# A change to a kernel

A Trainium2 kernel in Tile. Each change is traced through the code before it is run; then its result is given, and at the end why.

## The inputs

From the reference program:

~~~python
D_MODEL = 1024
BATCH = 1
SEQ = 256
DEPTH = 2
CHUNK = 64
MEM_LEN = 256
Q_BLOCK = 128
N_MIXERS = 2
DA_HEADS = 6
DA_HEAD_DIM = 64
DA_WIDTH = DA_HEADS * 2 * DA_HEAD_DIM
HG_HEADS = 6
HG_KEY_DIM = 128
HG_VAL_DIM = 128
HG_KEY_WIDTH = HG_HEADS * HG_KEY_DIM
HG_VAL_WIDTH = HG_HEADS * HG_VAL_DIM
MEM_HEADS = 4
MEM_HEAD_DIM = 64
MEM_WIDTH = MEM_HEADS * MEM_HEAD_DIM
MIX_WIDTH = DA_WIDTH + MEM_WIDTH
D_FF_DENSE = 2816
N_EXPERTS = 8
TOP_K = 2
D_FF_EXPERT = 3584
EPS = 1e-6
MASK_VALUE = -1e30
N_A = (DEPTH + 1) // 2
N_B = DEPTH // 2
kernel_name = "hybrid_diffattn_hgrn2_moe_trunk"
F32 = jnp.float32
_drawn_inputs = setup_inputs
def setup_inputs(seed: int = 0) -> dict:
    key = jax.random.key(seed)
    ks = iter(jax.random.split(key, 40))
    D = D_MODEL
    res = (2.0 * DEPTH) ** -0.5
    def nrm(shape, scale):
        return jax.random.normal(next(ks), shape, F32) * scale
    def gain(shape):
        return 1.0 + 0.02 * jax.random.normal(next(ks), shape, F32)
    return {
        "x": nrm((BATCH, SEQ, D), 1.0),
        "mem": nrm((BATCH, MEM_LEN, D), 1.0),
        "a_norm_mix": gain((N_A, D)),
        "a_w_in": nrm((N_A, D, 3 * DA_WIDTH + MEM_WIDTH), D ** -0.5),
        "a_lam_q1": nrm((N_A, DA_HEAD_DIM), 0.1),
        "a_lam_k1": nrm((N_A, DA_HEAD_DIM), 0.1),
        "a_lam_q2": nrm((N_A, DA_HEAD_DIM), 0.1),
        "a_lam_k2": nrm((N_A, DA_HEAD_DIM), 0.1),
        "a_subln": gain((N_A, 2 * DA_HEAD_DIM)),
        "a_mem_norm": gain((N_A, D)),
        "a_w_mem_kv": nrm((N_A, D, 2 * MEM_WIDTH), D ** -0.5),
        "a_w_out": nrm((N_A, MIX_WIDTH, D), MIX_WIDTH ** -0.5 * res),
        "b_norm_mix": gain((N_B, D)),
        "b_w_in": nrm((N_B, D, 2 * HG_KEY_WIDTH + 2 * HG_VAL_WIDTH + MEM_WIDTH), D ** -0.5),
        "b_lb_logits": nrm((N_B, HG_KEY_WIDTH), 0.5),
        "b_out_norm": gain((N_B, HG_VAL_DIM)),
        "b_mem_norm": gain((N_B, D)),
        "b_w_mem_kv": nrm((N_B, D, 2 * MEM_WIDTH), D ** -0.5),
        "b_w_out": nrm((N_B, HG_VAL_WIDTH + MEM_WIDTH, D), (HG_VAL_WIDTH + MEM_WIDTH) ** -0.5 * res),
        "dense_norm": gain((N_A, D)),
        "dense_w_gate_up": nrm((N_A, D, 2 * D_FF_DENSE), D ** -0.5),
        "dense_w_down": nrm((N_A, D_FF_DENSE, D), D_FF_DENSE ** -0.5 * res),
        "moe_norm": gain((N_B, D)),
        "moe_router": nrm((N_B, D, N_EXPERTS), D ** -0.5),
        "moe_w_gate_up": nrm((N_B, N_EXPERTS, D, 2 * D_FF_EXPERT), D ** -0.5),
        "moe_w_down": nrm((N_B, N_EXPERTS, D_FF_EXPERT, D), D_FF_EXPERT ** -0.5 * res),
        "final_norm": gain((D,)),
    }
def setup_inputs(seed=0):
    import zlib
    import numpy as np
    out = dict(_drawn_inputs(seed))
    spreads = {}
    factors = {'a_lam_k1': 3.43,
     'a_lam_q2': 3.707,
     'a_subln': 7.065,
     'a_mem_norm': 8.0,
     'b_norm_mix': 4.832,
     'b_out_norm': 24.296,
     'b_mem_norm': 27.337,
     'dense_norm': 4.795,
     'moe_norm': 11.164,
     'final_norm': 7.884}
    for name, (base, spread) in spreads.items():
        noise = np.random.default_rng([zlib.crc32(name.encode()), seed]).standard_normal(out[name].shape)
        drawn = base * np.exp(spread * noise) if base else spread * noise
        out[name] = __import__('jax').numpy.asarray(drawn.astype(out[name].dtype))
    for name, factor in factors.items():
        out[name] = (out[name] * factor).astype(out[name].dtype)
    return out
~~~

## The kernel

This version passes the check below. Parts that the changes do not touch are left out, as marked.

~~~python
import math
from contextlib import ExitStack, contextmanager
import numpy as np
import concourse.bass as bass
import concourse.tile as tile
from concourse import mybir
from concourse._compat import with_exitstack
from concourse.engine_type import EngineType
F32 = mybir.dt.float32
F32R = mybir.dt.float32r
I32 = mybir.dt.int32
AF = mybir.ActivationFunctionType
ALU = mybir.AluOpType
AX = mybir.AxisListType
P = 128
# ... lines 16 to 20 left out
DW = 768
# ... lines 22 to 24 left out
NE = 8
FFE = 3584
NJ = FFE // 512
# ... lines 28 to 37 left out
R_SUB, R_ON, R_LAM, R_END = 0, 128, 256, 512
G_A, G_AM, G_D, G_B, G_BM, G_MO, G_COLS = range(7)
RAW, RAW2, HL = 4, 5, 3
SB = 3
LINE = 64
NT = 10 + 4 + 4 + 33 + 13 + 4
def _consts():
    c = np.zeros((P, C_END), np.float32)
    i = np.arange(P)
    c[:, C_ID:C_ID + P] = np.eye(P)
    c[:, C_UP:C_UP + P] = i[:, None] < i[None, :]
    c[:, C_ONE:C_ONE + P] = 1.0
    c[:, C_IOTA:C_IOTA + P] = i[None, :] + 1
    t = np.zeros((P, T_END), np.float32)
    k = np.arange(S)
    for off, q0, nk in ((0, 0, 128), (128, 128, 256)):
        q = q0 + i
        d = np.abs(q[:, None] - k[None, :nk]).astype(np.float32)
        t[:, off:off + nk] = np.where(k[None, :nk] // 64 <= q[:, None] // 64, d, BIG)
    u = np.zeros((P, 9, P), np.float32)
    msk = np.zeros((P, 2, 7, 64), np.int32)
    for l in range(8):
        b = 1 << l
        for tl in range(1 + (l == 7)):
            for col in range(P):
                g = tl * P + col
                mid = g // (2 * b) * (2 * b) + b
                tau = tl * P + i
                if g >= mid:
                    u[:, l + tl, col] = (tau >= mid) & (tau <= g)
                else:
                    u[:, l + tl, col] = (tau > g) & (tau < mid)
        if l < 7:
            n = np.arange(64)
            near = i[:, None] // (2 * b) == n[None, :] // b
            msk[:, 0, l] = near & (i[:, None] % (2 * b) < b)
            msk[:, 1, l] = near & (i[:, None] % (2 * b) >= b)
    return c, t, u.reshape(P, 9 * P), msk.reshape(P, 14 * 64)
def _kb(w, c0, n=256):
    return w[:, c0:c0 + n].reshape(KB, P, n).transpose(1, 0, 2)
def _stream(i):
# ... lines 79 to 84 stand in the diff
        add(_kb(aw, 256 * t))
        add(_kb(aw, 768 + 256 * t))
    add(_kb(aw, 1536))
    add(_kb(aw, 2304))
    for t in range(2):
        add(_kb(kv[0], 256 * t))
    for c0 in (1792, 2048):
        add(_kb(aw, c0))
    for t in range(2):
        add(_kb(kv[1], 256 * t))
    for t in range(4):
        add(_kb(i["a_w_out"][0], 256 * t))
    gu, dn = i["dense_w_gate_up"][0], i["dense_w_down"][0]
    for f in range(FFD // 256):
        add(_kb(gu, 256 * f))
        add(_kb(gu, FFD + 256 * f))
# ... lines 101 to 108 stand in the diff
    units = [(e, j) for e in range(NE) for j in range(NJ)]
    def down(e, j):
        for h in range(2):
            add(dn[e, 512 * j:512 * j + 512, 512 * h:512 * h + 512].reshape(4, P, 512).transpose(1, 0, 2))
    for e, j in units:
        for base in (0, FFE):
            for h in range(2):
                add(gu[e, 512 * h:512 * h + 512, base + 512 * j:base + 512 * j + 512].reshape(4, P, 512).transpose(1, 0, 2))
        down(e, j)
    return np.stack(out)
class Weights:
    def __init__(self, nc, wts, pool, order, queue, side=None):
        self.nc, self.wts, self.order, self.queue, self.side = nc, wts, order, queue, side
        self.pool, self.ring, self.turn = pool, [(pool, "raw", RAW)] * RAW, 0
        self.loads = self.splits = self.used = 0
        self.raw, self.ready, self.late = [], [], []
        self.limit = self.fine = len(order)
        self.refills, self.whole = 0, None
    def load(self, parts=1):
        if self.loads >= len(self.order):
            return
        pool, tag, bufs = self.ring[self.turn]
        self.turn = (self.turn + 1) % len(self.ring)
        raw = pool.tile([P, TW], F32, tag=tag, bufs=bufs, name="raw")
        w = TW // parts
        self.raw.append(raw)
        src = self.wts[self.order[self.loads]]
        self.loads += 1
        return [lambda c=c: self.queue.dma_start(raw[:, c:c + w], src[:, c:c + w]) for c in range(0, TW, w)]
    def extend(self, pool, tag, bufs=1, once=False):
        self.ring[self.turn:self.turn] = [(pool, tag, bufs)] * bufs
        at = self.turn
        for _ in range(bufs):
            self.issue()
        if once:
            del self.ring[at]
            self.turn = at % len(self.ring)
    def cut(self, n):
        return 1 if n < self.fine else 2 if n < len(self.order) - 1 else 4
    def issue(self):
        for dma in self.load(self.cut(self.loads)) or ():
# ... lines 150 to 153 left out
    def pieces(self, parts):
# ... lines 155 to 162 left out
        def first(c):
            self.nc.scalar.activation(hi[:, c:c + w], raw[:, c:c + w], AF.Copy)
# ... lines 165 to 181 left out
    def split_most(self, choose):
# ... lines 183 to 186 left out
        def parts(c):
            self.nc.scalar.activation(hi[:, :c], raw[:, :c], AF.Copy)
# ... lines 189 to 193 left out
    def next(self, held=0):
        while self.whole is not None and self.refills < self.used:
            self.refill()
        while self.splits < min(self.used - held + HL, self.limit):
            self.split(self.cut(self.splits))
        while len(self.late) >= self.splits - self.used > 0:
            self.catch_up()
        self.used += 1
        return self.ready.pop(0)
# ... lines 203 to 214 left out
class Side:
# ... lines 216 to 219 left out
    def add(self, pos, fn, *args):
        self.after(self.base + pos - self.at, fn, *args)
# ... lines 222 to 224 left out
    def tick(self):
        self.at += 1
        self.run(self.at)
# ... lines 228 to 235 left out
def trunk(ctx, tc, xT_in, memT_in, wts, gcols, grows, rows, lbl, router, cst_in, tab_in, u_in, msk_in, out):
    nc = tc.nc
    V, A, T, G = nc.vector, nc.scalar, nc.tensor, nc.gpsimd
# ... lines 239 to 247 left out
    def pa():
        return ps.tile([P, 512], F32, tag="a", bufs=3, name="pa")
# ... lines 250 to 253 left out
    side = Side()
    W = Weights(nc, wts, wp, list(range(NT + NE * NJ * 6)), nc.sync, side)
# ... lines 256 to 262 left out
    W.order[NT:] = moe_order
    def mm3(o, sh, sl, mh, ml, first, last):
        T.matmul(o, lhsT=sh, rhs=mh, start=first, stop=False)
        T.matmul(o, lhsT=sh, rhs=ml, start=False, stop=False)
        T.matmul(o, lhsT=sl, rhs=mh, start=False, stop=last)
    def split(hi, lo, src):
        A.activation(hi, src, AF.Copy)
        V.tensor_tensor(out=lo, in0=src, in1=hi.bitcast(F32), op=ALU.subtract)
    def v2(o):
        return o.rearrange("p (a b) -> p a b", a=2)
    def rstd_of(ss, n, width):
        m = main.tile([P, 4], F32, name="meansq", bufs=4)
        r = main.tile([P, 4], F32, name="rstd", bufs=8)
        V.tensor_scalar(m[:, :width], ss, 1.0 / n, EPS, op0=ALU.mult, op1=ALU.add)
        G.tensor_tensor(out=r[:, :width], in0=m[:, :width], in1=nhalf[:, :width], op=ALU.pow)
        return r
    def scaled_blocks(hi, lo, xT, gi, ks):
        for k in ks:
            gk = gc[:, gi * KB + k:gi * KB + k + 1]
            A.activation(hi[:, k], xT[:, k], AF.Copy, scale=gk)
            V.scalar_tensor_tensor(lo[:, k], xT[:, k], gk, hi[:, k].bitcast(F32), op0=ALU.mult, op1=ALU.subtract)
    class Norm:
# ... lines 285 to 296 left out
            for h in range(2):
                for i in range(2):
                    T.matmul(self.o[:, i:i + 1], lhsT=self.sq[KB // 2 - 1][:, h, i * P:(i + 1) * P], rhs=one,
                             start=h == 0 and i == 0, stop=h == 1 and i == 1)
        def rsqrt(self):
            self.r = rstd_of(self.o[:, 0:2], D, 2)
        def diag(self):
            self.dg = t1.tile([P, 2, P], F32, name="dg")
            for i in range(2):
                V.tensor_scalar(self.dg[:, i], ident, self.r[:, i:i + 1], None, op0=ALU.mult)
        def spread(self):
            o = pc()
            T.matmul(o[:, :S], lhsT=cst[:, C_ONE:C_ONE + P], rhs=self.dg.rearrange("p a b -> p (a b)"), start=True, stop=True)
            self.row = t1.tile([P, S], F32, name="row", bufs=2)
            A.activation(self.row, o[:, :S], AF.Copy)
        def blocks(self, at, xT, ks):
            side.after(at, self.square, xT, ks)
            side.after(at + 2, self.sum, ks)
        def plan(self, at, diag=5, spread=7):
            for d, fn in ((0, self.reduce), (2, self.rsqrt), (diag, self.diag), (spread, self.spread)):
                side.after(at + d, fn)
    def hilo():
        return (main.tile([P, KB, S], F32R, tag="hh", name="hh"), main.tile([P, KB, S], F32R, tag="hl", name="hl"))
    ALLK = tuple(range(KB))
    def group(o, act, w, tok, b, ks, first, last):
        hh, hl = act
        wh, wl = w
        for n, k in enumerate(ks):
            if tok:
                c = slice(b * P, b * P + P)
                mm3(o[:, b], hh[:, k, c], hl[:, k, c], wh[:, k], wl[:, k], first and n == 0, last and n == len(ks) - 1)
            else:
                c = slice(b * P, b * P + P)
                mm3(o[:, b], wh[:, k, c], wl[:, k, c], hh[:, k], hl[:, k], first and n == 0, last and n == len(ks) - 1)
            if n % 2:
                side.tick()
    def taken(held=0):
        return tuple(t.rearrange("p (k n) -> p k n", k=KB) for t in W.next(held))
    def product(act, tok):
        w = taken()
        o = v2(pa())
# ... lines 338 to 343 stand in the diff
        for m, ks in enumerate(stages):
            for o, w in zip(os, ws):
                for b in range(2):
                    group(o, act, w, tok, b, ks, m == 0 and b == 0, m == len(stages) - 1 and b == 1)
        return os
    def times_row(dst, o, row):
        V.tensor_tensor(out=dst, in0=o, in1=row.unsqueeze(1).to_broadcast([P, 2, S]), op=ALU.mult)
    def times_col(dst, o, r):
        for i in range(2):
            A.activation(dst[:, i], o[:, i], AF.Copy, scale=r[:, i:i + 1])
    def transposed(hi, lo, m, k2):
        o = pc()
        for k in range(2):
            for i in range(2):
                c = (2 * k2 + k) * P
                T.transpose(out=o[:, k * S + i * P:k * S + i * P + P], in_=m[:, i, c:c + P], identity=ident)
        split(hi[:, 2 * k2:2 * k2 + 2].rearrange("p a b -> p (a b)"),
              lo[:, 2 * k2:2 * k2 + 2].rearrange("p a b -> p (a b)"), o)
    class Softmax:
        def maxima(self, pl, s, srcs, scale):
            self.pl, self.s, self.srcs, self.scale = pl, s, srcs, scale
            self.mx = pl.tile([P, 4], F32, name="mx", bufs=3)
            n = 0
            for src in srcs:
                V.tensor_reduce(out=self.mx[:, n:n + src.shape[1]], in_=src, axis=AX.X, op=ALU.max)
                n += src.shape[1]
            V.tensor_scalar(self.mx, self.mx, -scale, None, op0=ALU.mult)
        def exps(self):
            self.r = self.pl.tile([P, 4], F32, name="sm", bufs=4)
            n = 0
            for src in self.srcs:
                for m in range(src.shape[1]):
                    A.activation(self.s[:, n], src[:, m], AF.Exp, bias=self.mx[:, n:n + 1], scale=self.scale,
                                 accum_out=self.r[:, n:n + 1])
                    n += 1
        def invert(self):
            V.reciprocal(out=self.r, in_=self.r)
    class MemAttention(Softmax):
        def __init__(self, pl, nb, banks, i, mixed):
            self.pl, self.nb, self.banks, self.i, self.mixed, self.pT, self.om = pl, nb, banks, i, mixed, {}, {}
        def scores(self, qm, km):
            i = self.i
            self.o = [self.banks(), self.banks()]
            for h2 in range(2):
                for hh in range(2):
                    rs = slice(hh * MD, hh * MD + MD)
                    T.matmul(self.o[hh][:, h2 * M:(h2 + 1) * M], lhsT=qm[rs, h2, i * P:(i + 1) * P], rhs=km[rs, h2],
                             start=True, stop=True)
        def maximum(self):
            s = self.pl.tile([P, MH, M], F32, tag="s", bufs=self.nb, name="sm_s")
            self.maxima(self.pl, s, [v2(self.o[0]), v2(self.o[1])], MD ** -0.5)
        def turn(self, hh):
            pt = pc()
            for h2 in range(2):
                for m in range(2):
                    n = h2 * 2 + m
                    T.transpose(out=pt[:, n * P:(n + 1) * P], in_=self.s[:, hh * 2 + h2, m * P:(m + 1) * P], identity=ident)
            self.pT[hh] = t1.tile([P, 4, P], F32, tag="sq", name="pT", bufs=3)
            A.activation(self.pT[hh].rearrange("p a b -> p (a b)"), pt, AF.Copy)
        def values(self, hh, vm):
            om = pc()
            for h2 in range(2):
                h = h2 * 2 + hh
                for m in range(2):
                    T.matmul(om[:, h2 * MD:(h2 + 1) * MD], lhsT=self.pT[hh][:, h2 * 2 + m], rhs=vm[:, m, h * MD:(h + 1) * MD],
                             start=m == 0, stop=m == 1)
            self.om[hh] = om
        def scaled(self, hh):
            V.tensor_tensor(out=self.mixed[:, self.i, DW:].rearrange("p (h2 hh d) -> p h2 hh d", h2=2, hh=2)[:, :, hh],
                            in0=self.om[hh][:, :P].rearrange("p (h d) -> p h d", h=2),
                            in1=self.r[:, 2 * hh:2 * hh + 2].unsqueeze(2).to_broadcast([P, 2, MD]), op=ALU.mult)
        def plan(self, at, qm, km, vm):
# ... lines 416 to 419 left out
            for hh in range(2):
                side.add(at + 9 + 2 * hh, self.turn, hh)
                side.add(at + 12 + 2 * hh, self.values, hh, vm)
                side.add(at + 13 + 2 * hh, self.scaled, hh)
# ... lines 424 to 439 left out
    with pool("ta", "right") as ta:
        tab = ta.tile([P, T_END], F32, name="tab")
        for h, dma in enumerate(W.load(4)):
            nc.sync.dma_start(xT[:, 2 * h:2 * h + 2], xT_in[:, 2 * h:2 * h + 2])
            dma()
        for n in range(2):
            for dma in W.load(4):
# ... lines 447 to 449 left out
        for q, (first, rest) in enumerate(W.pieces(4)):
# ... lines 451 to 453 left out
        W.split(4)
# ... lines 455 to 460 left out
        W.split(4)
# ... lines 462 to 471 left out
        vt = ta.tile([P, 2, DW], F32, name="vt")
        qm = ta.tile([P, 2, S], F32, name="qm")
        mixed = mp.tile([P, 2, D], F32, tag="mixed", name="mixed")
        def scalars():
            ljunk = ta.tile([P, 64], F32, name="ljunk")
            for n in range(2):
                a = rw[:, R_LAM + n * 128:R_LAM + n * 128 + 64]
                b = rw[:, R_LAM + n * 128 + 64:R_LAM + n * 128 + 128]
                V.scalar_tensor_tensor(ljunk, a, 1.0, b, op0=ALU.mult, op1=ALU.mult, accum_out=lam[:, n:n + 1])
            A.activation(lam[:, 0:2], lam[:, 0:2], AF.Exp)
            V.scalar_tensor_tensor(lam[:, 2:3], lam[:, 1:2], -LAM0, lam[:, 0:1], op0=ALU.add, op1=ALU.subtract)
            V.tensor_scalar(sub, rw[:, R_SUB:R_SUB + P], 1.0 - LAM0, None, op0=ALU.mult)
        def gained():
            V.tensor_tensor(out=wr, in0=wr, in1=gc[:, G_MO * KB:(G_MO + 1) * KB].unsqueeze(2).to_broadcast([P, KB, NE]), op=ALU.mult)
        def lower():
# ... lines 487 to 489 left out
            V.tensor_tensor(out=lb[:, 0], in0=lb[:, 0], in1=lb[:, 1], op=ALU.mult)
            V.tensor_tensor(out=lb[:, 1], in0=lb[:, 0], in1=lb[:, 0], op=ALU.subtract)
            V.tensor_scalar(lb[:, 2], lb[:, 1], -1.0, 1.0, op0=ALU.mult, op1=ALU.add)
        class DiffAttention(Softmax):
            def __init__(self, t, i):
                self.t, self.i, self.nk = t, i, P * (i + 1)
            def scores(self):
                t, i, nk = self.t, self.i, self.nk
                self.o = [pb(), pb()]
                for h in range(2):
                    c = slice(h * nk, h * nk + nk)
                    for m in range(2):
                        rs = slice(m * 64, m * 64 + 64)
                        T.matmul(self.o[m][:, c], lhsT=qT[rs, 2 * t + h, i * P:(i + 1) * P], rhs=kT[rs, 2 * t + h, :nk],
                                 start=True, stop=True)
            def biased(self):
# ... lines 506 to 508 left out
                for h in range(2):
                    for m in range(2):
                        V.scalar_tensor_tensor(s[:, 2 * h + m], tb, -8.0 * SLOPES[2 * t + h],
                                               self.o[m][:, h * nk:h * nk + nk], op0=ALU.mult, op1=ALU.add)
                self.maxima(ta, s, [s], 0.125)
            def combine(self):
# ... lines 515 to 517 left out
                V.tensor_scalar(rl, r, lam[:, 2:3], None, op0=ALU.mult)
                for h in range(2):
                    V.tensor_scalar(s[:, 2 * h + 1], s[:, 2 * h + 1], rl[:, 2 * h + 1:2 * h + 2], None, op0=ALU.mult)
                    V.scalar_tensor_tensor(s[:, 2 * h], s[:, 2 * h], r[:, 2 * h:2 * h + 1], s[:, 2 * h + 1],
                                           op0=ALU.mult, op1=ALU.add)
            def turn(self):
# ... lines 524 to 530 left out
                A.activation(self.aT, pt[:, :2 * nk].rearrange("p (a b) -> p a b", a=2 * i + 2), AF.Copy)
            def values(self):
                t, i = self.t, self.i
                o = pc()
                for h in range(2):
                    c = (2 * t + h) * P
                    for k in range(i + 1):
                        T.matmul(o[:, h * P:(h + 1) * P], lhsT=self.aT[:, h * (i + 1) + k], rhs=vt[:, k, c:c + P],
                                 start=k == 0, stop=k == i)
                self.ov = ta.tile([P, 2 * P], F32, name="ov", bufs=3)
                A.activation(self.ov, o[:, :2 * P], AF.Copy)
# ... lines 542 to 547 left out
            def norm(self):
                t, i = self.t, self.i
                for h in range(2):
                    V.scalar_tensor_tensor(mixed[:, i, (2 * t + h) * P:(2 * t + h + 1) * P], self.ov[:, h * P:(h + 1) * P],
                                           self.r2[:, h:h + 1], sub, op0=ALU.mult, op1=ALU.mult)
# ... lines 553 to 572 left out
        for u, (p0, v0) in enumerate(((26, 62), (36, 64), (48, 90), (56, 92), (66, 98), (76, 100))):
# ... lines 574 to 580 left out
        os = [products_staged(act, False, pairs, 1)[0] for _ in range(2)] + [product(act, False)]
        for n in range(6):
            times_row((qT, kT)[n % 2][:, n // 2 * 2:n // 2 * 2 + 2], os[n] if n < 3 else product(act, False), nx.row)
        def mem_kv(n):
            times_row(kmv[n][0], product(ma[n], False), nm.row)
            times_col(kmv[n][1], product(ma[n], True), nm.r)
        def values(t):
            times_col(vt[:, :, t * 256:(t + 1) * 256], product(act, True), nx.r)
        values(0)
        times_row(qm, product(act, False), nx.row)
# ... lines 591 to 598 left out
    with pool("td", "right") as td:
# ... lines 600 to 611 left out
        os = products_staged(oact, False, ((0, 1, 2, 3), (6, 7), (4, 5)), 1)
        for t in range(4):
            residual(t, os[t] if t < 1 else product(oact, False))
        side.phase()
        nd.plan(9, 4, 6)
        def wide(dst):
            wh, wl = taken()
            for b in range(2):
                o = pa()
                c = slice(b * P, b * P + P)
                for k in ALLK:
                    T.matmul(o, lhsT=wh[:, k, c], rhs=dhl[:, k].rearrange("p n s -> p (n s)"), start=k == 0, stop=False)
                    T.matmul(o[:, :S], lhsT=wl[:, k, c], rhs=dhl[:, k, 0], start=False, stop=k == KB - 1)
                    if k % 2:
                        side.tick()
                A.activation(dst[:, b], o[:, S:], AF.Copy)
                V.tensor_tensor(out=dst[:, b], in0=o[:, :S], in1=dst[:, b], op=ALU.add)
        def ff(first=False):
# ... lines 630 to 642 left out
            V.tensor_tensor(out=up, in0=up, in1=sg, op=ALU.mult)
# ... lines 644 to 647 left out
        def ff_down(n, a):
            wh, wl = (t.rearrange("p (f n) -> p f n", f=2) for t in W.next())
            last = n == FFD // 256 - 1
            for c in range(KB):
                for f in range(2):
                    mm3(acc[c // 2][:, c % 2 * S:(c % 2 + 1) * S], wh[:, f, c * P:(c + 1) * P], wl[:, f, c * P:(c + 1) * P],
                        a[0][:, f], a[1][:, f], n == 0 and f == 0 and c % 2 == 0, last and f == 1 and c % 2 == 1)
                side.tick()
# ... lines 656 to 658 left out
        nb = Norm()
        def settle(c):
            ks = (2 * c, 2 * c + 1)
            sl = xT[:, 2 * c:2 * c + 2]
            V.tensor_tensor(out=sl, in0=v2(acc[c]), in1=sl, op=ALU.add)
            scaled_blocks(*act_b, xT, G_B, ks)
            nb.blocks(8 - c, xT, ks)
        prev = ff(True)
        acc = [pb(), pb(), pc(), pc()]
        for n in range(1, FFD // 256):
            cur = ff()
            ff_down(n - 1, prev)
            prev = cur
        ff_down(FFD // 256 - 1, prev)
        act = act_b
        side.phase()
        nb.plan(15, 4, 8)
    with pool("th", "left") as th:
        te = t1s.enter_context(pool("te", "right"))
        uc = te.tile([P, 9, P], F32R, name="uc")
        G.dma_start(uc, u_in.rearrange("p (l t) -> p l t", l=9))
        msk = th.tile([P, 2, 7, 64], I32, name="msk")
        nc.gpsimd.dma_start(msk, msk_in.rearrange("p (s l t) -> p s l t", s=2, l=7))
        sig = th.tile([P, NH, S], F32, tag="sg", name="sig")
        kT = th.tile([P, NH, S], F32, name="kT")
        qT = th.tile([P, NH, S], F32, name="qT")
        qm = te.tile([P, 2, S], F32, name="qm")
        fh = te.tile([P, 2, NH, P], F32R, name="fh")
        fl = te.tile([P, 2, NH, P], F32R, name="fl")
        def forget(t, o):
            fz = th.tile([P, 2, S], F32, tag="att", name="fz", bufs=2)
            times_row(fz, o, nb.row)
            sl = slice(2 * t, 2 * t + 2)
            def gates():
                A.activation(sig[:, sl], fz, AF.Sigmoid)
                A.activation(kT[:, sl], fz, AF.Sigmoid, scale=-1.0)
            def keys():
                V.tensor_scalar(sig[:, sl], sig[:, sl], TINY, None, op0=ALU.max)
                for h in (2 * t, 2 * t + 1):
                    V.tensor_scalar(kT[:, h], kT[:, h], lb[:, 2, h:h + 1], None, op0=ALU.mult)
            side.after(2, gates)
# ... lines 700 to 711 stand in the diff
                                    in1=rw[:, R_ON:R_ON + P].unsqueeze(1).to_broadcast([P, 2, P]), op=ALU.mult)
            side.after(3, silu)
        def logs():
            for h in range(NH):
                A.activation(sig[:, h], sig[:, h], AF.Ln, bias=lb[:, 1, h:h + 1], scale=lb[:, 2, h:h + 1])
        def turn_logs(h2):
            o = pc()
            for i in range(2):
                for hh in range(2):
                    n = i * 2 + hh
                    T.transpose(out=o[:, n * P:(n + 1) * P], in_=sig[:, 2 * h2 + hh, i * P:(i + 1) * P], identity=ident)
            split(fh[:, :, 2 * h2:2 * h2 + 2], fl[:, :, 2 * h2:2 * h2 + 2], o.rearrange("p (i h t) -> p i h t", i=2, h=2))
        def turn_x(i, k4):
            o = pc()
            for k in range(4):
                T.transpose(out=o[:, k * P:(k + 1) * P], in_=xT[:, 4 * k4 + k, i * P:(i + 1) * P], identity=ident)
            A.activation(x[:, i, k4 * 512:(k4 + 1) * 512], o, AF.Copy)
        class Hgrn:
            def __init__(self, g):
                self.g = g
                self.z, self.o = {}, {}
            def decay(self, n):
                if n == 0:
                    self.e = [main.tile([P, 4, 2, 2, P], F32, tag="xT", name="e0")]
                elif n == 4:
                    self.e.append(th.tile([P, 4, 2, 2, P], F32, name="e1"))
                l4, hh, i = n // 4, n // 2 % 2, n % 2
                h = 2 * self.g + hh
                o = pb()
                for c0, c1, l0 in ((0, 4, 0),) if l4 == 0 else (((0, 4, 4),) if i == 0 else ((0, 3, 4), (3, 4, 8))):
                    rhs = uc[:, l0:l0 + c1 - c0].rearrange("p l t -> p (l t)")
                    ov = o[:, c0 * P:c1 * P]
                    T.matmul(ov, lhsT=fh[:, i, h], rhs=rhs, start=True, stop=False)
                    T.matmul(ov, lhsT=fl[:, i, h], rhs=rhs, start=False, stop=True)
                A.activation(self.e[l4][:, :, hh, i], o.rearrange("p (l t) -> p l t", l=4), AF.Exp)
            def qk(self):
                return (t[:, 2 * self.g:2 * self.g + 2].rearrange("p h t -> p (h t)") for t in (qT, kT))
            def diagonal(self):
                q2, k2 = self.qk()
                self.at = th.tile([P, 4, P], F32, name="att", bufs=2)
                o = pc()
# ... lines 753 to 755 left out
                V.tensor_tensor(out=self.at, in0=o.rearrange("p (n t) -> p n t", n=4),
                                in1=ident.unsqueeze(1).to_broadcast([P, 4, P]), op=ALU.mult)
            def decayed(self, l):
# ... lines 759 to 764 left out
                if l == 7:
                    for dst, src, i in ((zs, k2, 0), (zm, q2, 1)):
                        V.tensor_tensor(out=dst, in0=src.rearrange("p (h i t) -> p h i t", h=2, i=2)[:, :, i],
                                        in1=el.rearrange("p (h i t) -> p h i t", h=2, i=2)[:, :, i], op=ALU.mult)
# ... lines 769 to 772 left out
                for i in range(2):
                    V.tensor_tensor(out=zm[:, :, 64 * i:64 * i + 64].rearrange("p h (n b) -> p h n b", b=b),
                                    in0=part((q2, k2)[i], i, 1 - i), in1=part(el, i, 1 - i), op=ALU.mult)
                    V.tensor_tensor(out=rows[:, :, :, i], in0=part((k2, q2)[i], i, i), in1=part(el, i, i), op=ALU.mult)
            def level(self, l):
                zs, zm = self.z[l]
                self.o[l] = o = pc()
                for hh in range(2):
                    T.matmul(o[:, hh * P:(hh + 1) * P], lhsT=zs[:, hh], rhs=zm[:, hh], start=True, stop=True)
            def merge(self, l):
# ... lines 783 to 789 left out
                else:
                    self.a7 = th.tile([P, 2, P], F32, name="a7")
                    A.activation(self.a7, o, AF.Copy)
            def flip(self):
                o = v2(pc()[:, :2 * P])
                second = self.at.rearrange("p (h i) t -> p h i t", i=2)[:, :, 1]
                for hh in range(2):
                    T.transpose(out=o[:, hh], in_=second[:, hh], identity=ident)
                A.activation(second, o, AF.Copy)
            def outer(self):
                o = self.ov = pc()
                for hh in range(2):
                    h = 2 * self.g + hh
                    vh = [vt[:, i, h * P:(h + 1) * P] for i in range(2)]
                    T.matmul(o[:, hh * P:(hh + 1) * P], lhsT=self.at[:, 2 * hh], rhs=vh[0], start=True, stop=True)
                    o1 = o[:, 2 * P + hh * P:2 * P + (hh + 1) * P]
                    T.matmul(o1, lhsT=self.at[:, 2 * hh + 1], rhs=vh[1], start=True, stop=False)
                    T.matmul(o1, lhsT=self.a7[:, hh], rhs=vh[0], start=False, stop=True)
                self.ss = th.tile([P, 4], F32, name="ss4", bufs=2)
                for n in range(4):
                    i, h = n // 2, 2 * self.g + n % 2
                    A.activation(mixed[:, i, h * P:(h + 1) * P], o[:, n * P:(n + 1) * P], AF.Square, accum_out=self.ss[:, n:n + 1])
            def rms(self):
                self.r = rstd_of(self.ss, P, 4)
            def norm(self):
                for n in range(4):
                    i, h = n // 2, 2 * self.g + n % 2
                    V.scalar_tensor_tensor(mixed[:, i, h * P:(h + 1) * P], self.ov[:, n * P:(n + 1) * P], self.r[:, n:n + 1],
                                           gs[:, i, h], op0=ALU.mult, op1=ALU.mult)
            def plan(self, at, step, out_at):
                for n in range(8):
                    side.add(at + n, self.decay, n)
                side.add(at + 5, self.diagonal)
                for l in range(8):
                    p0 = at + 5 + int(step * l)
                    side.add(p0, self.decayed, l)
                    side.add(p0 + 2, self.level, l)
                    side.add(p0 + 3, self.merge, l)
                side.add(out_at - 2, self.flip)
                side.add(out_at, self.outer)
                side.add(out_at + 2, self.rms)
                side.add(out_at + 5, self.norm)
        def prefetch():
            t1s.close()
            W.extend(ctx.enter_context(pool("raw2", "right")), "raw2", RAW2)
        side.add(97, prefetch)
        side.add(51, logs)
        for i in range(2):
            for k4 in range(2):
                side.add(27 + 6 * i + 3 * k4, turn_x, i, k4)
        for h2 in range(3):
            side.add(57 + h2, turn_logs, h2)
        hg = [Hgrn(g) for g in range(3)]
        for g, (p0, v0) in enumerate(((63, 93), (75, 98), (88, 109))):
            hg[g].plan(p0, 1.4, v0)
        first, second = products_staged(act, False, ((0, 1, 2, 3), (4, 5), (6, 7)), 2)
        third = product(act, False)
        x = keep.tile([P, 2, D], F32, tag="x", name="x")
        forget(0, first)
        forget(1, second)
# ... lines 850 to 865 stand in the diff
            transposed(*oact, mixed, k2)
        ws = [taken(n) for n in range(2)]
        os = [v2(pa()) for _ in range(2)]
        for o, w in zip(os, ws):
            for b in range(2):
                group(o, oact, w, True, b, (6, 7, 0, 1, 2, 3), b == 0, False)
        side.run(side.base + 120)
        transposed(*oact, mixed, 2)
    mo = ctx.enter_context(pool("mo", "left"))
    raw3 = ctx.enter_context(pool("raw3", "right"))
    gain = [mo.tile([P, 256], F32, tag=("gx", "gT")[t // 2], bufs=2, name="gain") for t in range(4)]
    for t in range(4):
        nc.sync.dma_start(gain[t], bass.AP(tensor=grows.tensor, offset=grows.offset + 256 * t, ap=[[0, P], [1, 256]]))
    W.extend(mp, "mixed")
    W.extend(raw3, "raw3")
    xgh = main.tile([P, 2, D], F32R, tag="xT", name="xgh")
    xgl = mo.tile([P, 2, D], F32R, name="xgl")
    bits = mo.tile([P, 16], F32, name="bits")
    ss = bits[:, 0:8].rearrange("p (a b) -> p a b", a=2)
    o_lg = pb()
    low = mo.tile([P, NE, NE], I32, name="low")
    V.memset(low, 0)
    for e in range(1, NE):
        V.memset(low[:, e, 0:e], 1)
    back = mo.tile([P, P], F32, name="back")
    V.memset(back[:, 0:HALF], 0.0)
    V.memset(back[:, HALF:P], -float(HALF))
    fold = mo.tile([P, HALF], F32, name="fold")
    V.tensor_tensor(out=fold, in0=ident[:, 0:HALF], in1=ident[:, HALF:P], op=ALU.add)
    pads = mo.tile([P, 16], F32, name="pads")
    count_by = mo.tile([P, 2, P], F32R, name="count_by")
    A.activation(count_by.rearrange("p a b -> p (a b)"), cst[:, C_UP:C_UP + 2 * P], AF.Copy)
    def route_x(t, o, tb):
        ts_ = slice(tb[0], tb[-1] + 1)
        xs = x[:, ts_, t * 256:(t + 1) * 256]
        V.tensor_tensor(out=xs, in0=o[:, ts_], in1=xs, op=ALU.add)
    def route_turn(t, tb):
        o = pc()
        for k in range(2):
            for i in tb:
                n = k * 2 + i
                T.transpose(out=o[:, n * P:(n + 1) * P], in_=x[:, i, t * 256 + k * P:t * 256 + (k + 1) * P], identity=ident)
        xgT = mo.tile([P, 2, 2, P], F32, tag="alm", name="xgT", bufs=3)
        ts_ = slice(tb[0], tb[-1] + 1)
        A.activation(xgT[:, :, ts_], o.rearrange("p (k i n) -> p k i n", k=2, i=2)[:, :, ts_], AF.Copy)
        turned[t, tb] = xgT
    def route_split(t, tb):
        cs_ = slice(t * 256, (t + 1) * 256)
        ts_ = slice(tb[0], tb[-1] + 1)
        xg = mo.tile([P, 2, 256], F32, tag="ahm", name="xg", bufs=3)
        V.tensor_tensor(out=xg[:, ts_], in0=x[:, ts_, cs_], in1=gain[t].unsqueeze(1).to_broadcast([P, len(tb), 256]), op=ALU.mult)
        split(xgh[:, ts_, cs_], xgl[:, ts_, cs_], xg[:, ts_])
    def warm(n):
        o = pa()
# ... lines 920 to 927 left out
    def squares(t):
        cs_ = slice(t * 256, (t + 1) * 256)
# ... lines 930 to 933 left out
    for t in range(4):
        if t < 2:
            o = os[t]
            for b in range(2):
                group(o, oact, ws[t], True, b, (4, 5), False, b == 1)
        elif t < 3:
            o = product(oact, True)
        else:
            w = taken()
            for b in range(2):
                o = v2(pa())
# ... lines 945 to 959 left out
    W.split()
    squares(3)
    W.extend(main, "hl", once=True)
# ... lines 963 to 971 left out
    V.tensor_tensor(out=eq, in0=lj, in1=le, op=ALU.is_ge)
    V.tensor_tensor(out=gt, in0=lj, in1=le, op=ALU.is_gt)
    V.copy_predicated(gt, low.unsqueeze(1).to_broadcast([P, 2, NE, NE]), eq)
    V.tensor_reduce(out=rank, in_=gt, axis=AX.X, op=ALU.add)
    V.tensor_scalar(sel_r, rank, 1.5, None, op0=ALU.is_lt)
# ... lines 977 to 989 left out
    def slots_of(e):
        slots = mo.tile([P, P], F32, name="slots")
        V.scalar_tensor_tensor(slots, back, few_of[:, 0, e:e + 1], iota, op0=ALU.mult, op1=ALU.add)
        return slots
    slots0 = slots_of(0)
    V.scalar_tensor_tensor(pos, o[:, :2 * NE].rearrange("p (i e) -> p i e", i=2), 1.0, sel, op0=ALU.add, op1=ALU.mult)
# ... lines 996 to 1003 left out
    def pad_act():
        A.activation(pads[:, 0:1], one, AF.Copy)
# ... lines 1006 to 1008 left out
    class Gather:
# ... lines 1010 to 1012 left out
        def onehot(self):
# ... lines 1014 to 1023 left out
            self.x = main.tile([P, 2, KB, P], F32R, tag="hh" if self.e % 2 == 0 else "hl", name="xs")
            self.t = {}
        def rows(self, q):
            o = pc()
            cs_ = slice(256 * q, 256 * q + 256)
# ... lines 1029 to 1032 left out
            A.activation(self.t[q], o[:, :256], AF.Copy)
        def turn(self, q):
# ... lines 1035 to 1039 left out
            A.activation(hi, o, AF.Copy)
            def rest(dst, c):
                V.tensor_tensor(out=dst[:, :, c], in0=o[:, :, c], in1=hi[:, :, c].bitcast(F32), op=ALU.subtract)
            choose(self.n, lambda: rest(lo, slice(0, P)), lambda: rest(hi, slice(HALF, P)))
# ... lines 1044 to 1048 left out
        def scales(self):
# ... lines 1050 to 1056 left out
            A.activation(self.gT, v2(o[:, :2 * P]), AF.Copy)
            self.cs = mo.tile([P, 2], F32, name="cs", bufs=2)
            A.activation(self.cs, o[:, 2 * P:2 * P + 2], AF.Copy)
# ... lines 1060 to 1069 left out
    def combine():
        s2 = bits[:, 8:10]
        V.tensor_reduce(out=s2, in_=ss, axis=AX.X, op=ALU.add)
        rx = rstd_of(s2, D, 2)
        mx = bits[:, 10:12]
        V.tensor_reduce(out=mx, in_=lg, axis=AX.X, op=ALU.max)
        den = bits[:, 12:14]
        V.tensor_tensor(out=comb, in0=lg, in1=mx.unsqueeze(2).to_broadcast([P, 2, NE]), op=ALU.subtract)
        for i in range(2):
            A.activation(comb[:, i], comb[:, i], AF.Exp, scale=rx[:, i:i + 1])
        V.tensor_tensor(out=comb, in0=comb, in1=sel, op=ALU.mult)
        V.tensor_reduce(out=den, in_=comb, axis=AX.X, op=ALU.add)
        V.reciprocal(out=den, in_=den)
        V.tensor_tensor(out=den, in0=den, in1=rx[:, 0:2], op=ALU.mult)
        V.tensor_tensor(out=cr[:, :, :, 0], in0=comb, in1=den.unsqueeze(2).to_broadcast([P, 2, NE]), op=ALU.mult)
        V.tensor_tensor(out=cr[:, :, :, 1], in0=sel, in1=rx[:, 0:2].unsqueeze(2).to_broadcast([P, 2, NE]), op=ALU.mult)
        most = bits[:, 14:15]
        V.tensor_reduce(out=most, in_=few_of[:, 1], axis=AX.X, op=ALU.max)
# ... lines 1088 to 1091 left out
    def products(n, o, st, w, ks, first, last, lead=None, also=()):
        wh, wl, *raw = (t.rearrange("p (k n) -> p k n", k=4) for t in w)
        assert not raw or ks == ALL4 and lead is None
        def many():
            if lead:
                lead[0]()
            for m, k in enumerate(ks):
                T.matmul(o, lhsT=st[0][:, k], rhs=wh[:, k], start=first and m == 0, stop=False)
            for k in ks:
                T.matmul(o, lhsT=st[1][:, k], rhs=wh[:, k], start=False, stop=False)
            for m, k in enumerate(ks):
                T.matmul(o, lhsT=st[0][:, k], rhs=wl[:, k], start=False, stop=last and m == len(ks) - 1)
            for fn, _ in also:
                fn()
        def few():
            if lead:
                lead[1]()
            halves = slice(0, 256), slice(256, 512)
            parts = (slice(0, 512),) if lead else halves
# ... lines 1111 to 1113 left out
            for m, k in enumerate(split):
                for c in halves if raw and m else (slice(0, 512),):
                    T.matmul(o[:, c], lhsT=st[0][:, k], rhs=wh[:, k, c], start=first and m == 0 and not raw, stop=False)
            for k in split:
                for c in parts:
                    T.matmul(o[:, c], lhsT=st[0][:, k], rhs=wl[:, k, c], start=False, stop=last and k == split[-1] and c == parts[-1])
# ... lines 1120 to 1123 left out
    class Unit:
# ... lines 1125 to 1141 left out
        def gate(self, h, w, prev, mid=None):
            if h == 0:
                self.og = pa()
# ... lines 1145 to 1148 left out
        def up(self, h, w, prev):
            if h == 0:
                self.ou = pa()
# ... lines 1152 to 1155 left out
            def many():
                if h == 0:
                    A.activation(self.sg, self.og, AF.Silu, scale=cs[:, 1:2])
                else:
                    V.scalar_tensor_tensor(self.su, self.ou, cs[:, 0:1], self.sg, op0=ALU.mult, op1=ALU.mult)
                    if both:
                        pad_act()
            def few():
                if h == 0:
                    A.activation(self.sg, self.og, AF.Copy, scale=cs[:, 1:2])
                else:
                    A.activation(self.sv, self.ou, AF.Copy, scale=cs[:, 0:1])
                    pad_dve()
            self.tile(self.ou, h, w, None, (self.follow(prev, 2) if h == 0 else ()) + ((many, few),))
        def steps(self, step):
# ... lines 1171 to 1186 left out
            def few():
                if step == 0:
                    for m, src in enumerate((self.sg, self.sv)):
# ... lines 1190 to 1192 left out
                elif step == 1:
                    A.activation(self.act, self.o[:, :n], AF.Silu)
                    V.tensor_tensor(out=self.act, in0=self.o[:, n:2 * n], in1=self.act, op=ALU.mult)
                else:
                    act = self.act.rearrange("p (f n) -> p f n", f=4)
                    A.activation(hi[:, :, 0:HALF], act, AF.Copy)
# ... lines 1199 to 1217 left out
    class Scatter:
# ... lines 1219 to 1223 left out
        def add(self, c, i):
            yh, yl = self.s[c]
            o = pc()
            T.matmul(o, lhsT=self.ga.gT[:, i], rhs=yh, start=True, stop=False)
            T.matmul(o, lhsT=self.ga.gT[:, i], rhs=yl, start=False, stop=True)
            sl = x[:, i, c * 512:(c + 1) * 512]
            V.tensor_tensor(out=sl, in0=o, in1=sl, op=ALU.add)
        def split_halves(self):
            for n in (2, 3):
                self.s[n] = tuple(mo.tile([P, 512], F32R, tag=t, bufs=3, name="y2")[:, :256] for t in ("ahm", "alm"))
                A.activation(self.s[n][0], self.y[1][:, (n - 2) * 256:(n - 1) * 256], AF.Copy)
# ... lines 1235 to 1237 left out
        def add_half(self, n):
# ... lines 1239 to 1243 left out
            sl = x[:, :, 512 + n * 256:768 + n * 256]
            V.tensor_tensor(out=sl, in0=o, in1=sl, op=ALU.add)
    count = []
    ssf = mo.tile([P, 2, 3], F32, name="ssf")
    def squares_of(c, w, n):
        for i in range(2):
# ... lines 1250 to 1252 left out
            else:
                junk = mo.tile([P, 256], F32, tag="gx", name="junk", bufs=2)
                V.scalar_tensor_tensor(junk, x[:, i, c:c + w], 1.0, x[:, i, c:c + w], op0=ALU.mult, op1=ALU.mult,
                                       accum_out=ssf[:, i, n:n + 1])
    def experts(W, pos, cr, ga, mid=None):
        prev, scat = None, None
        for e in range(NE):
            y = []
            gn = Gather(e + 1, pos, cr, ga.both) if e + 1 < NE else None
            for j in range(NJ):
                u = Unit(ga, j, y)
                last = e == NE - 1 and j == NJ - 1
                if last:
                    W.limit -= 3
# ... lines 1267 to 1272 left out
                for h in range(2):
                    u.gate(h, W.next(), prev, mid if e == j == h == 0 else None)
# ... lines 1275 to 1280 left out
                for h in range(2):
                    u.up(h, W.next(), prev)
# ... lines 1283 to 1286 left out
                if last:
                    W.limit += 1
                if prev is not None:
                    for c in range(2):
                        prev.down(c, W.next())
                        if last and c == 0:
                            for step in range(3):
                                u.turn(step)
                            W.limit += 1
# ... lines 1296 to 1304 left out
        prev.down(0, W.next())
        W.limit += 1
        scat = Scatter(prev.ga, prev.y)
        parts = W.pieces(4)
# ... lines 1309 to 1317 left out
        prev.down(1, W.next(), half)
# ... lines 1319 to 1323 left out
    W.side = None
    W.fine = len(W.order) - 8
    def start():
        g0.turn(3)
        g0.scales()
        W.catch_up()
# ... lines 1330 to 1336 left out
    W.whole = whole
    experts(W, pos, cr, g0, start)
    grow = mp.tile([P, TW], F32, tag="mixed", name="grow")[:, :D]
    nc.sync.dma_start(grow, bass.AP(tensor=grows.tensor, offset=grows.offset + D, ap=[[0, P], [1, D]]))
    def finish(queue):
        res = wp.tile([P, TW], F32, tag="raw", bufs=RAW, name="res").rearrange("p (i n) -> p i n", i=2)
        s2 = bits[:, 8:10]
        V.tensor_reduce(out=s2, in_=ssf, axis=AX.X, op=ALU.add)
        r = rstd_of(s2, D, 2)
        halves = [slice(c, c + 512) for c in (0, 512)]
        for cs_ in halves:
            V.tensor_tensor(out=res[:, 1, cs_], in0=x[:, 1, cs_], in1=grow[:, cs_], op=ALU.mult)
        for cs_ in halves:
            A.activation(res[:, 1, cs_], res[:, 1, cs_], AF.Copy, scale=r[:, 1:2])
            queue.dma_start(out[P:2 * P, cs_], res[:, 1, cs_])
            V.scalar_tensor_tensor(res[:, 0, cs_], x[:, 0, cs_], r[:, 0:1], grow[:, cs_], op0=ALU.mult, op1=ALU.mult)
# ... lines 1353 to 1355 left out
        V.tensor_scalar(pos, pos, float(CAP), None, op0=ALU.subtract)
# ... lines 1357 to 1362 left out
def kernel(**inputs):
# ... lines 1364 to 1368 left out
    arrays = {
        "xT": f(i["x"][0].T.reshape(KB, P, S).transpose(1, 0, 2)),
        "memT": f(i["mem"][0].T.reshape(KB, P, S).transpose(1, 0, 2)),
        "wts": _stream(i),
        "gcols": np.concatenate([i[n][0].reshape(KB, P).T for n in ("a_norm_mix", "a_mem_norm", "dense_norm", "b_norm_mix",
# ... lines 1374 to 1377 left out
        "lbl": f(i["b_lb_logits"][0].reshape(NH, P).T),
        "router": f(i["moe_router"][0].reshape(KB, P, NE).transpose(1, 0, 2)),
# ... lines 1380 to 1388 left out
    return r.results[0]["out_0"].reshape(1, S, D)
~~~

## The check

Each version is built for the chip and then run in the instruction-level simulator with its race detector on. The run must end, and the outputs must be finite and agree with the reference within bounds. A version can fail by a data race, a semaphore race, a deadlock, NaN or inf, wrong values, a read of memory that it has not written, or a refusal by the build. The simulator fills memory that was never written with NaN and refuses most reads of bytes that still belong to an earlier tile. Tile gives a tile its slot at its first write; tiles of one tag take their slots in the order in which the code first writes them, while other ready work may be reordered; a deadlock over slots is found when the kernel is built.

## Change 1, to the kernel above

~~~diff
--- before.py
+++ after.py
@@ -79,6 +79,9 @@
     out = []
     def add(a):
         out.append(np.ascontiguousarray(a).reshape(P, TW))
+    def pair(w, c0):
+        for h in range(2):
+            add(w[512 * h:512 * h + 512, c0:c0 + 512].reshape(4, P, 512).transpose(1, 0, 2))
     aw, bw = i["a_w_in"][0], i["b_w_in"][0]
     kv = [i["a_w_mem_kv"][0], i["b_w_mem_kv"][0]]
     for t in range(3):
@@ -101,8 +104,13 @@
         if f > 0:
             add(dn[256 * (f - 1):256 * f].reshape(2, P, D).transpose(1, 0, 2))
     add(dn[FFD - 256:].reshape(2, P, D).transpose(1, 0, 2))
-    for c0 in (768, 1024, 1280, 2304, 2560, 2816, 3072, 0, 256, 512, 1536, 1792, 2048):
+    for c0 in (768, 1024, 1280):
         add(_kb(bw, c0))
+    pair(bw, 2304)
+    for c0 in (2816, 3072, 0, 256, 512):
+        add(_kb(bw, c0))
+    pair(bw, 1536)
+    add(_kb(bw, 2048))
     for t in range(4):
         add(_kb(i["b_w_out"][0], 256 * t))
     gu, dn = i["moe_w_gate_up"][0], i["moe_w_down"][0]
@@ -338,6 +346,17 @@
         for b in range(2):
             group(o, act, w, tok, b, ALLK, True, True)
         return o
+    def product_pair(act):
+        os = [pa(), pa()]
+        hh, hl = act
+        for h in range(2):
+            wh, wl = (t.rearrange("p (k n) -> p k n", k=4) for t in W.next())
+            for i in range(2):
+                c = slice(i * P, i * P + P)
+                for k in range(4):
+                    mm3(os[i], hh[:, 4 * h + k, c], hl[:, 4 * h + k, c], wh[:, k], wl[:, k], h == 0 and k == 0, h == 1 and k == 3)
+                    side.tick()
+        return os
     def products_staged(act, tok, stages, n):
         ws = [taken(m) for m in range(n)]
         os = [v2(pa()) for _ in range(n)]
@@ -700,12 +719,12 @@
             side.after(6, keys)
         def output_gate(t, o):
             for i in range(2):
-                A.activation(gs[:, i, 2 * t:2 * t + 2].rearrange("p h t -> p (h t)"), o[:, i], AF.Sigmoid,
+                A.activation(gs[:, i, 2 * t:2 * t + 2].rearrange("p h t -> p (h t)"), o[i], AF.Sigmoid,
                              scale=nb.r[:, i:i + 1])
             def silu():
                 for i in range(2):
                     sl = gs[:, i, 2 * t:2 * t + 2].rearrange("p h t -> p (h t)")
-                    V.scalar_tensor_tensor(sl, o[:, i], nb.r[:, i:i + 1], sl, op0=ALU.mult, op1=ALU.mult)
+                    V.scalar_tensor_tensor(sl, o[i], nb.r[:, i:i + 1], sl, op0=ALU.mult, op1=ALU.mult)
                 sl = gs[:, :, 2 * t:2 * t + 2].rearrange("p i h t -> p i h t")
                 for i in range(2):
                     V.tensor_tensor(out=sl[:, i], in0=sl[:, i],
@@ -850,16 +869,20 @@
         forget(2, third)
         mixed = mp.tile([P, 2, D], F32, tag="mixed", name="mixed")
         gs = th.tile([P, 2, NH, P], F32, name="gs")
-        for t in range(3):
-            output_gate(t, product(act, True))
+        os = product_pair(act)
+        for t in range(2):
+            output_gate(t, [o[:, t * 256:(t + 1) * 256] for o in os])
+        o = product(act, True)
+        output_gate(2, [o[:, 0], o[:, 1]])
         times_row(qm, product(act, False), nb.row)
         for i in range(2):
             MemAttention(te, 1, pa, i, mixed).plan(57 + 16 * i, qm, *kmv[1])
         for t in range(3):
             times_row(qT[:, 2 * t:2 * t + 2], product(act, False), nb.row)
         vt = th.tile([P, 2, DW], F32, tag="sg", name="vt")
-        for t in range(3):
-            times_col(vt[:, :, t * 256:(t + 1) * 256], product(act, True), nb.r)
+        for i, o in enumerate(product_pair(act)):
+            A.activation(vt[:, i, 0:512], o, AF.Copy, scale=nb.r[:, i:i + 1])
+        times_col(vt[:, :, 512:], product(act, True), nb.r)
         side.run(side.base + 107)
         oact = hilo()
         for k2 in (3, 0, 1):
~~~

### Trace

1. Inventory, in the diff's order.
 - `_stream`: `pair` adds two tiles, each 512 rows by 512 columns.
 - `_stream`: the 13 `_kb(bw, ...)` tiles become 3 + 2 + 5 + 2 + 1 tiles.
 - `product_pair`: two `pa()` banks (PSUM tag "a", bufs 3), two `W.next()` calls, one `side.tick()` per `mm3`.
 - `output_gate`: `o[:, i]` becomes `o[i]`, both for the Sigmoid and inside `silu`.
 - Call sites: gates 0 and 1 come from one pair, gate 2 from `product`. For `vt`, columns 0:512 come from one pair and 512: from `product`.

2. Stream count and order. The old list has 13 entries and the new one has 3 + 2 + 5 + 2 + 1 = 13, so `NT` with its term 13 still holds. Consumption is forget 768, 1024, 1280; gates 2304 to 2815 as a pair, then 2816; qm 3072; qT 0, 256, 512; v 1536 to 2047 as a pair, then 2048. This matches the new stream. One `pair` tile is (4, 128, 512) transposed to (128, 4, 512), which is 2048 values per partition. `_kb` gives 8 × 256 = 2048, so the `reshape(P, TW)` works. Closed.

3. Arithmetic in `product_pair`. Tile h holds contraction rows 512h + 128k + p. The stationary operand is `hh[:, 4 * h + k, c]`, the same contraction block, with tokens `c` of block i. For h=0, i=0, k=0 start is set on `os[0]`; for h=0, i=1, k=0 it is set on `os[1]`. A middle trip, h=1, i=0, k=0, uses block 4 with neither start nor stop. The last trip, h=1, i=1, k=3, uses block 7 and stops. Could the second start clear the first group's bits? The two `pa()` tiles are [P, 512] F32, 2 KiB each, hence one bank each. The Trainium skill's PSUM page says a first matmul clears bits only in the bank that holds its output, and that one output must fit a bank; 512 fp32 columns do fit. Values are right.

4. Shapes in `output_gate`. For t = 0 and 1, `o[:, t*256:(t+1)*256]` is [P, 256] per token block; `gs[:, i, 2t:2t+2]` flattened is 2 × 128 = 256. Gate 2 passes `[o[:, 0], o[:, 1]]` with 256 columns each. ScalarE and VectorE may read PSUM, and each instruction has one PSUM tensor input. Legal.

5. PSUM slots of tag "a". Could `silu` hold the pair's banks too long? Both silus of the pair are queued with `side.after(3, silu)`, so they are issued at the third tick of the following `product(act, True)`, which has 8 ticks. That product takes the third slot. The qm product, whose first write needs a slot of the pair, comes after those readers in code. Closed by that order.

6. Tick count. `group` ticks when `n % 2`, so with 8 blocks it gives 4 ticks per token block and 8 per `product`. `product_pair` gives 2 × 2 × 4 = 16, equal to two products. Totals at later points are unchanged, but what has been written at each inner tick must be followed.

7. Positions from `side.phase()` before this block. `products_staged` with stages of 4, 2 and 2 blocks gives 2 + 1 + 1 = 4 ticks, times 2 tiles and 2 column blocks: 16. `third` brings 24. As a cross-check, `nb.plan(15, 4, 8)` puts `spread` at 23, just before `forget(0, first)` needs `nb.row` at 24; the count agrees with a base at zero here. The gates go 24 → 40 (pair) → 48. qm ends at 56, and the attention plan starts at 57. The qT products end at 80. The v work then spans 80 to 104, agreeing with `side.run(side.base + 107)`.

8. Consumers of `gs` and `vt`. `gs` for gates 0 and 1 is finished by tick 43. Its first `norm` is at out_at + 5 = 93 + 5 = 98, so the later start of gate 0 does no harm.

9. Who reads `vt`, and when? `hg[g].plan(p0, 1.4, v0)` uses v0 = 93, 98, 109, and `side.add(out_at, self.outer)` queues `outer` at those positions. `outer` takes `vh = [vt[:, i, h * P:(h + 1) * P] for i in range(2)]` with h = 2g + hh.
 - g=0: columns 0:256, position 93.
 - g=1: columns 256:512, position 98.
 - g=2: columns 512:768, position 109.

10. When were these columns written before the change? Product t=0 ended at tick 88 and `times_col` wrote 0:256 then, ahead of 93. Product t=1 ended at 96 and wrote 256:512, ahead of 98. Product t=2 ended at 104, ahead of 109. Each consumer stood just behind its producer.

11. And after it? `for i, o in enumerate(product_pair(act)):` evaluates the whole call, ticks 81 through 96, before the first `A.activation(vt[:, i, 0:512], o, AF.Copy, ...)` is traced. At tick 93 the loops stand at h=1, i=1: h=0 covers 81 to 88, h=1 with i=0 covers 89 to 92, and 93 is h=1, i=1, k=0. There `side.tick()` runs `outer` of g=0. Its matmuls with `rhs=vh[0]` and `rhs=vh[1]` are issued before any instruction has written `vt`.

12. Which `vt` does the closure see? The name was rebound by `vt = th.tile([P, 2, DW], F32, tag="sg", name="vt")` ahead of the call, so the read names the new tile of tag "sg", not the tile of `ta`. That tag's memory last carried `sig`. No write to the new tile stands earlier in program order, so no dependency can make the read wait for the copies at 96; those later writes are ordered behind the read instead. The bodies of `Side.after`, `run` and `phase` are left out, but the cross-checks in steps 7 and 10 fix positions to ticks.

13. Remaining readers: g=1 at 98 and g=2 at 109 come after the writes at 96 and 104. `prefetch` at 97 concerns the t1s pools and sees the same tick as before.

14. Weighing. Stream order, accumulation, PSUM banks and gate timing hold. One fault is certain on every schedule: `outer` of head pair 0 at tick 93 reads columns 0:256 of `vt`, whose first write follows tick 96. A read of a tile not yet written, in a slot last used by `sig`, should be reported as such. A build-time refusal or stall over the slotless tile is a less likely form of the same fault.

Verdict before the run: it reads memory that it has not written, or goes out of bounds (chance of passing: 4 in 100).

### Result

The version read memory that it had not written, or went out of bounds.

~~~text
RuntimeError: Attempt to read data for sbuf tensor vt_4342 (id: 424) accessed memory that's potentially conflicting with
  - sig_3479 (line 217, id: 341)
~~~

## Trying a fix

Steps 9 to 12 found this fault: `vt_4342` is the new tag "sg" tile, and `sig_3479` is the earlier tile whose bytes `outer` of g=0 meets at tick 93. Both token blocks of columns 0:256 must be written before that tick. Delaying `outer` instead would prolong its hold on `at` and `a7`.

~~~diff
--- before.py
+++ after.py
@@ -347,5 +347,5 @@
             group(o, act, w, tok, b, ALLK, True, True)
         return o
-    def product_pair(act):
+    def product_pair(act, defer=False):
         os = [pa(), pa()]
         hh, hl = act
@@ -356,5 +356,6 @@
                 for k in range(4):
                     mm3(os[i], hh[:, 4 * h + k, c], hl[:, 4 * h + k, c], wh[:, k], wl[:, k], h == 0 and k == 0, h == 1 and k == 3)
-                    side.tick()
+                    if not (defer and h == 1 and i == 1):
+                        side.tick()
         return os
     def products_staged(act, tok, stages, n):
@@ -881,6 +882,8 @@
             times_row(qT[:, 2 * t:2 * t + 2], product(act, False), nb.row)
         vt = th.tile([P, 2, DW], F32, tag="sg", name="vt")
-        for i, o in enumerate(product_pair(act)):
+        for i, o in enumerate(product_pair(act, True)):
             A.activation(vt[:, i, 0:512], o, AF.Copy, scale=nb.r[:, i:i + 1])
+        for _ in range(4):
+            side.tick()
         times_col(vt[:, :, 512:], product(act, True), nb.r)
         side.run(side.base + 107)
~~~

The v pair now ticks 12 times, to 92. Both copies into `vt` come next, then ticks 93 to 96, so `outer` of g=0 follows its producers. The total stays 16, and g=1 at 98 and g=2 at 109 are unmoved. The order among tiles from `pc()` is unchanged, and the pair's banks are read before tick 93. What remains is a slot stall or another fault hidden by the first, likely only in left-out lines. Chance of passing: 86 in 100.

The patched version deadlocked.

~~~text
DeadlockException: Deadlock detected!
Tile a7_4529 (needed by I-4530, InstActivation from kernel.py::812) is waiting for a slot of tag 'a7' (without tag= or offset=, a tile's tag is its name) of pool 'th' (bufs=1); all of that tag's slots are held by a7_4320.
If the tiles on a line above must be live at the same time, raise bufs= for their tag or give some of them another tag.
  line 1412, in kernel: with tile.TileContext(nc) as tc:
~~~

### A second try, on top of the first

The read of unwritten `vt` is no longer what stops the check; the first patch fell short by one tick and made a wait cycle. `a7` has one slot in `th`. For g=1, `merge` of level 7 stands at 75 + 5 + int(1.4 * 7) + 3 = 92 and writes `a7_4529` on ScalarE. `a7_4320` belongs to g=0 and is last read by its `outer` at 93. That `outer` now needs the `vt` copies, also ScalarE work, and the patch traced them after tick 92. The waiting activation most likely stops the copies behind it, so the slot is never freed. Before change 1, columns 0:256 were copied after tick 88, ahead of that write. The repair can put the copies ahead of tick 92; deferring all eight ticks of the second tile does so and adds no memory.

~~~diff
--- before.py
+++ after.py
@@ -356,5 +356,5 @@
                 for k in range(4):
                     mm3(os[i], hh[:, 4 * h + k, c], hl[:, 4 * h + k, c], wh[:, k], wl[:, k], h == 0 and k == 0, h == 1 and k == 3)
-                    if not (defer and h == 1 and i == 1):
+                    if not (defer and h == 1):
                         side.tick()
         return os
@@ -884,5 +884,5 @@
         for i, o in enumerate(product_pair(act, True)):
             A.activation(vt[:, i, 0:512], o, AF.Copy, scale=nb.r[:, i:i + 1])
-        for _ in range(4):
+        for _ in range(8):
             side.tick()
         times_col(vt[:, :, 512:], product(act, True), nb.r)
~~~

Both copies now stand after tick 88, where the passing kernel wrote columns 0:256. The `a7` write at 92 then waits only for an `outer` whose `vt` columns are already queued. Ticks stay 8 + 8, and both `W.next()` calls keep the positions of the old products. Two banks of tag "a" are held instead of one; their readers follow at once. A remaining slot conflict in left-out lines is possible but unlikely. Chance of passing: 88 in 100.

The patched version passed the check.

The pass confirms that the last patch cures both faults, the unwritten `vt` and the wait over `a7`, in the build and the simulator; it was not run on a chip. It keeps the v pair, but the callbacks of ticks 89 to 96 no longer stand among the matmuls of that pair's second weight tile; the code makes them after both copies. That the waiting activation held back the copies was a guess at how the wait arose; the pass agrees with it but does not test it alone.

## Why change 1 failed

The rule comes in part from the stated check: most reads of bytes that still belong to an earlier tile are refused. Of itself, Tile does not make a read wait for a write that the code makes later; such a write is ordered behind the read instead. In the first kernel, `times_col` after tick 88 protected columns 0:256 and the one after 96 protected 256:512.

The second fault has its own rule, from the deadlock message: with one slot for a tag, the first write of the next tile waits for the last use of the one before, so nothing which that use needs may depend on work held behind the waiting write. Copies after tick 88 satisfy both rules.

On a chip, the failing version's matmuls would take leftover bytes as values, and the later copies could not correct that: harm by the code's order. This was reasoned from the code, not run.

The trace in hindsight. The trace's forecast was right. Step 11 decided it, with step 9's positions and step 10's old write times. Steps 7 and 12 rest on left-out bodies of `Side` and checked them only by cross-checks; the message bears out the tile and tag of step 12. The patched version keeps `product_pair` for the gates and for v, so its pass supports steps 2, 3, 4, 5 and 8 in the simulator. The first try's forecast missed the slot of `a7`, which the trace had not followed either.

To carry over. When a change merges products so that their results are written only after the whole merged call, recheck every callback scheduled by tick inside that call against the new time of the writes to what it reads, even if the total tick count is unchanged. When moving those writes or callbacks, check also which tiles are first written in between while every slot of their tag is held, and whether the uses that would free a slot need the moved work.
